# A change to a kernel

A Trainium2 kernel in raw Bass. Each change is traced through the code before it is run; then its result is given, and at the end why.

## The inputs

From the reference program:

~~~python
D_MODEL = 1024
BATCH = 1
SEQ = 1024
DEPTH = 1
DEC_BATCH = 8
DEC_SEQ = 4
PAST_LEN = 8192
PAGE_SIZE = 128
GROUP_DIM = 64
W_A = 6 * GROUP_DIM
W_B = 4 * GROUP_DIM
W_C = 6 * GROUP_DIM
D_MIX = W_A + W_B + W_C
D_IN = 2 * W_A + W_B + 3 * W_C
CONV_A_WIDTH = 31
CONV_A_HIST = CONV_A_WIDTH - 1
POOL_WINDOWS = (2, 4, 8, 16)
POOL_GROUP = W_B // len(POOL_WINDOWS)
POOL_HIST = max(POOL_WINDOWS) - 1
CONV_C_WIDTH = 3
CONV_C_HIST = CONV_C_WIDTH - 1
N_EXPERT_GROUPS = 4
EXPERTS_PER_GROUP = 4
N_EXPERTS = N_EXPERT_GROUPS * EXPERTS_PER_GROUP
TOP_K = 2
D_EXPERT = 512
LN_EPS = 1e-5
DEEPNORM_ALPHA = (2 * DEPTH) ** 0.25
DEEPNORM_BETA = (8 * DEPTH) ** -0.25
kernel_name = 'hybrid_conv_pool_shortconv_hiermoe_step'
_drawn_inputs = setup_inputs
def setup_inputs(seed: int = 0) -> dict:
    key = jax.random.key(seed)
    ks = jax.random.split(key, 32)
    f = jnp.float32
    nrm = lambda k, shape, s: jax.random.normal(k, shape, f) * s
    L = DEPTH
    return {
        'x_prompt': nrm(ks[0], (BATCH, SEQ, D_MODEL), 1.0),
        'x_sample': nrm(ks[1], (DEC_BATCH, DEC_SEQ, D_MODEL), 1.0),
        'state_conv_a': nrm(ks[2], (L, DEC_BATCH, CONV_A_HIST, W_A), 0.5),
        'state_pool_b': nrm(ks[3], (L, DEC_BATCH, POOL_HIST, W_B), 1.0),
        'state_conv_c': nrm(ks[4], (L, DEC_BATCH, CONV_C_HIST, W_C), 0.5),
        'w_in': nrm(ks[5], (L, D_MODEL, D_IN), D_MODEL ** -0.5),
        'b_in': nrm(ks[6], (L, D_IN), 0.02),
        'conv_a_w': nrm(ks[7], (L, CONV_A_WIDTH, W_A), CONV_A_WIDTH ** -0.5),
        'conv_a_b': nrm(ks[8], (L, W_A), 0.02),
        'ln_a_g': 1.0 + nrm(ks[9], (L, W_A), 0.02),
        'ln_a_b': nrm(ks[10], (L, W_A), 0.02),
        'w_pool': nrm(ks[11], (L, len(POOL_WINDOWS), POOL_GROUP, POOL_GROUP), POOL_GROUP ** -0.5),
        'pool_scale': 1.0 + nrm(ks[12], (L, W_B), 0.1),
        'conv_c_w': nrm(ks[13], (L, CONV_C_WIDTH, W_C), CONV_C_WIDTH ** -0.5),
        'w_out': nrm(ks[14], (L, D_MIX, D_MODEL), DEEPNORM_BETA * D_MIX ** -0.5),
        'b_out': nrm(ks[15], (L, D_MODEL), 0.02),
        'ln1_g': 1.0 + nrm(ks[16], (L, D_MODEL), 0.02),
        'ln1_b': nrm(ks[17], (L, D_MODEL), 0.02),
        'w_router_group': nrm(ks[18], (L, D_MODEL, N_EXPERT_GROUPS), D_MODEL ** -0.5),
        'b_router_group': nrm(ks[19], (L, N_EXPERT_GROUPS), 0.01),
        'w_router_expert': nrm(ks[20], (L, D_MODEL, N_EXPERTS), D_MODEL ** -0.5),
        'b_router_expert': nrm(ks[21], (L, N_EXPERTS), 0.01),
        'w_gate': nrm(ks[22], (L, N_EXPERTS, D_MODEL, D_EXPERT), D_MODEL ** -0.5),
        'w_up': nrm(ks[23], (L, N_EXPERTS, D_MODEL, D_EXPERT), D_MODEL ** -0.5),
        'w_down': nrm(ks[24], (L, N_EXPERTS, D_EXPERT, D_MODEL), DEEPNORM_BETA * D_EXPERT ** -0.5),
        'ln2_g': 1.0 + nrm(ks[25], (L, D_MODEL), 0.02),
        'ln2_b': nrm(ks[26], (L, D_MODEL), 0.02),
    }
def setup_inputs(seed=0):
    import zlib
    import numpy as np
    out = dict(_drawn_inputs(seed))
    spreads = {}
    factors = {'conv_a_b': 4.577,
     'ln_a_g': 20.035,
     'ln_a_b': 41.254,
     'b_out': 11.719,
     'b_router_group': 22.072,
     'b_router_expert': 20.41,
     'ln2_g': 21.992,
     'ln2_b': 21.958,
     'pool_scale': 3.786,
     'state_conv_c': 2.714}
    for name, (base, spread) in spreads.items():
        noise = np.random.default_rng([zlib.crc32(name.encode()), seed]).standard_normal(out[name].shape)
        drawn = base * np.exp(spread * noise) if base else spread * noise
        out[name] = __import__('jax').numpy.asarray(drawn.astype(out[name].dtype))
    for name, factor in factors.items():
        out[name] = (out[name] * factor).astype(out[name].dtype)
    return out
~~~

## The kernel

This version passes the check below. Parts that the changes do not touch are left out, as marked.

~~~python
from contextlib import ExitStack
import concourse.bass as bass
from concourse import mybir
F32 = mybir.dt.float32
F32R = mybir.dt.float32r
BF16 = mybir.dt.bfloat16
I32 = mybir.dt.int32
U32 = mybir.dt.uint32
ALU = mybir.AluOpType
ACT = mybir.ActivationFunctionType
AX = mybir.AxisListType.X
ds = bass.ds
P = 128
D = 1024
SEQ, DECB, DECT = 1024, 8, 4
NS = DECB * DECT
TOK = SEQ + NS
KD = D // P
NT = (TOK + P - 1) // P
GRP = TOK // 3
LASTP = SEQ - 2 * GRP
WA, WB, WC = 384, 256, 384
CA, CB, CC = WA // P, WB // P, WC // P
D_IN = 2 * WA + WB + 3 * WC
NCH = D_IN // P
TAPS, HA = 31, 30
HB = 15
HC = 2
NG, EPG = 4, 4
NE = NG * EPG
F = 512
KF = F // P
# ... lines 33 to 39 stand in the diff
         + [b for c in range(CC) for b in (BLK_CG + c, BLK_H + c)] + [BLK_BG + c for c in range(CC)])
LA, LAS = HA + SEQ, HA + DECT
EXTA = CA * (LA + DECB * LAS)
LB, LBS = HB + SEQ, HB + DECT
LC, LCS = HC + SEQ, HC + DECT
OFF_B = 2 * 2 * D
OFF_C = OFF_B + CB * (LB + DECB * LBS)
OFF_STAGE = OFF_C + CC * (LC + DECB * LCS)
OFF_BC = 4 * 2 * D
RAWW = OFF_BC + 3 * D
class Tally:
    def __init__(self, sem):
        self.sem, self.n = sem, 0
    def __call__(self, ins, by=1):
        ins.then_inc(self.sem, by)
        self.n = self.n + by
        return self.n
def build(nc, x_prompt, x_sample, st_a, st_b, st_c, w_in, b_in, conv_a_w, conv_a_b, ln_a_g, ln_a_b,
          w_pool, pool_scale, conv_c_w, w_out, b_out, ln1_g, ln1_b, w_rg, b_rg, w_re, b_re,
# ... lines 59 to 64 stand in the diff
        def sb(name, shape, dt):
            return ctx.enter_context(nc.sbuf_tensor(name, shape, dt))
        sems = {}
        def S(name):
            if name not in sems:
                sems[name] = ctx.enter_context(nc.semaphore(name))
            return sems[name]
        BIG = sb("BIG", [P, 2 * KD * TOK], F32R)
        WD = sb("WD", [P, 2 * KF * D], F32R)
        TH = sb("TH", [P, 3 * D], F32R)
        RAW = sb("RAW", [P, RAWW], F32)
        MIX = sb("MIX", [P, KD * TOK], F32)
        F2 = sb("F2", [P, 4 * TOK], F32)
        C = sb("C", [P, 912], F32)
        TRI = sb("TRI", [P, 2, P], BF16)
        NTI = sb("NTI", [P, 2 * NE + 1], I32)
# ... lines 81 to 90 left out
        wrt = const(KD * (NG + NE))
        brt = const(NG + NE)
        winv, wmin, tpos, rcnt = const(CB), const(CB), const(HB + 1), const(CB * (HB + 1))
        epsc, zc = const(1), const(1)
        def pcol(block):
            return pcB[:, block:block + 1] if isinstance(block, int) else pcB[:, ds(block, 1)]
        COL_CB, COL_G, COL_B, COL_PS, COL_CW = NCH, NCH + 3, NCH + 6, NCH + 9, NCH + 11
        xT = BIG[:, :].rearrange("p (s k t) -> p s k t", s=2, k=KD)
        wo = (BIG[:, :].rearrange("p (s x) -> p s x", s=2)[:, :, 0:KD * D].rearrange("p s (k n) -> p s k n", k=KD))
        win = WD[:, 0:4 * D].rearrange("p (q s k m) -> p q s k m", q=2, s=2, k=KD)
        mhl = WD[:, 4 * D:8 * D].rearrange("p (q s k m) -> p q s k m", q=2, s=2, k=KD)
        wd = WD[:, :].rearrange("p (s k n) -> p s k n", s=2, k=KF)
        xe = TH[:, 0:2 * D].rearrange("p (s k m) -> p s k m", s=2, k=KD)
        he = TH[:, 2 * D:3 * D].rearrange("p (s k m) -> p s k m", s=2, k=KF)
# ... lines 105 to 112 left out
        unit = [RAW[:, u * 2 * D:(u + 1) * 2 * D] if u < 4 else MIX[:, (u - 4) * 2 * D:(u - 3) * 2 * D]
                for u in range(6)]
        bc_g1, bc_b1, bc_bo = (RAW[:, OFF_BC + i * D:OFF_BC + (i + 1) * D] for i in range(3))
        mix = MIX[:, :].rearrange("p (c t) -> p c t", c=KD)
        gs = F2[:, 0:TOK]
        xrow = ([F2[:, 0:D], F2[:, TOK:TOK + D]] + [MIX[:, (2 + i) * D:(3 + i) * D] for i in range(NT - 3)]
                + [RAW[:, OFF_STAGE:OFF_STAGE + D]])
        wraw = [F2[:, 2 * TOK:2 * TOK + D], F2[:, 2 * TOK + D:2 * TOK + 2 * D]]
        trow = [F2[:, i * TOK:i * TOK + D] for i in range(3)]
        x1T = F2[:, 3 * TOK:3 * TOK + D].rearrange("p (k m) -> p k m", k=KD)
        moff = [4 * D]
# ... lines 124 to 128 left out
        def bank(b, n=512, rows=P):
            return PS[0:rows, b, 0:n]
# ... lines 131 to 140 left out
        it = mx(NTAB)
# ... lines 142 to 146 left out
        OHB = mx(2 * NT * NE).rearrange("p (k i e) -> p k i e", k=2, i=NT)
        OH1, OH2 = (OHB[:, k].rearrange("p i (g j) -> p i g j", g=NG) for k in range(2))
        prod = mx(NT * NE).rearrange("p (i g j) -> p i g j", i=NT, g=NG)
        Mb = mx(NT * NE // 2).bitcast(BF16).rearrange("p (i e) -> p i e", i=NT)
        ntf, inc, exc, ci, ci2 = (mx(NE) for _ in range(5))
# ... lines 152 to 155 left out
        oht = RAW[:, OFF_BC + NT * P:OFF_BC + NT * (P + 2 * NTAB)].bitcast(BF16
                  ).rearrange("p (k i h m) -> p k i h m", k=2, i=NT, h=2)
        ohe = RAW[:, OFF_BC + NT * (P + 2 * NTAB):OFF_BC + NT * (P + 4 * NTAB)
                  ].rearrange("p (k i m) -> p k i m", k=2, i=NT)
        tabf = mx(2 * NTAB)
        table = mx(NTAB).bitcast(U32)
        idxc = mx(1).bitcast(U32)
        diag = mx(4 * P).rearrange("p (q c m) -> p q c m", q=2, c=2)
        carrier = mx(4)
        xg, yrow, hid = F2[:, 0:D], F2[:, TOK:TOK + D], F2[:, 2 * TOK:2 * TOK + F]
        x1c = [RAW[:, i * D:(i + 1) * D] for i in range(8)] + [RAW[:, OFF_BC:OFF_BC + D]]
        bc_g2, bc_b2 = RAW[:, OFF_BC + D:OFF_BC + 2 * D], RAW[:, OFF_BC + 2 * D:OFF_BC + 3 * D]
        yg = [MIX[:, i * D:(i + 1) * D] for i in range(4)] + [F2[:, i * TOK:i * TOK + D] for i in range(4)]
# ... lines 169 to 191 left out
        def misc_ready(eng, name):
            eng.wait_ge(S("misc_done"), job_no[name] + 1)
        def taps(eng, c, n, w_of, bias, P_, S_, out, sem, base):
            for j in range(n):
                parts = [(out[:, ds(c, 1), h * 512:(h + 1) * 512],
                          P_[:, ds(c, 1), j + h * 512:j + (h + 1) * 512]) for h in range(2)]
                parts.append((out[:, ds(c, 1), SEQ:].rearrange("p a (b t) -> p (a b) t", b=DECB),
                              S_[:, ds(c, 1), :, j:j + DECT].rearrange("p a b t -> p (a b) t")))
                for h, (o, a) in enumerate(parts):
                    if j == 0 and bias is not None:
                        ins = eng.tensor_scalar(o, a, w_of(j), bias, ALU.mult, ALU.add)
                    elif j == 0:
                        ins = eng.tensor_scalar(o, a, w_of(j), None, ALU.mult)
                    else:
                        eng.wait_ge(sem, base + 3 * (j - 1) + h + 1)
# ... lines 207 to 231 stand in the diff
            eng.wait_ge(S("counts_ready"), 3)
            def one(e, splits):
                first, last = first_last(eng, e)
                with eng.If(first < last):
                    with eng.Fori(first, last) as t:
                        tile(t, e, False)
                tile(last, e, splits)
            with eng.Fori(0, NE - 1) as e:
                one(e, True)
            one(NE - 1, False)
        def load_unit(sp, e, u):
# ... lines 243 to 252 stand in the diff
            eng.wait_ge(S("mix_hi"), i + 1)
            eng.tensor_tensor(mhl[:, i % 2, 1, :, 0:M], mix[:, :, i * P:i * P + M],
                               mhl[:, i % 2, 0, :, 0:M].bitcast(F32), ALU.subtract).then_inc(S("mix_lo"), 1)
        def wo_lo(eng, u):
            eng.wait_ge(S("wo_hi"), u + 1)
            eng.tensor_tensor(unit_parts(u)[1], unit_raw(u), unit_parts(u)[0].bitcast(F32), ALU.subtract
                              ).then_inc(S("wo_lo"), 1)
        block = ctx.enter_context(nc.Block())
        @block.sync
        def _(sp):
            def load_x(i):
                sp.dma_start(xrow[i][0:rows_of(i)], xs if i == NT - 1 else xp[i * P:(i + 1) * P, :]
                             ).then_inc(S(f"x_rows{i}"), 16)
            def load_w(n, q, block_):
                src = w_in[0, :, ds(block_ * P, P)].rearrange("(k p) m -> p k m", p=P)
                sp.dma_start(wraw[q].rearrange("p (k m) -> p k m", k=KD), src).then_inc(S(f"win_raw{q}"), 16)
# ... lines 269 to 275 left out
            for src in (b_in, conv_a_b, ln_a_g, ln_a_b, pool_scale):
                n = src.shape[1] // P
                sp.dma_start(vec_rows[at:at + n, 1, :], src[0].rearrange("(c p) -> c p", p=P)
# ... lines 279 to 291 left out
            with sp.Fori(1, CA) as c:
                win_pair(2 * c, BLK_VAL + c, BLK_GATE + c)
            win_pair(N_U, BLK_U, BLK_U + 1)
            with sp.Fori(0, CC) as c:
# ... lines 296 to 303 left out
            def load_wo(u):
                sp.dma_start(unit_raw(u), w_out[0, u * 2 * P:(u + 1) * 2 * P, :].rearrange("(k p) n -> p k n", p=P)
# ... lines 306 to 329 left out
            for dst, src in ((bc_bo, b_out), (bc_g1, ln1_g), (bc_b1, ln1_b)):
                sp.dma_start(dst, src[0:1, :].to_broadcast((P, D))).then_inc(S("ln1_rows"), 16)
# ... lines 332 to 343 left out
                    sp.wait_ge(S("x1_turned"), i + 1)
                    load_t(i + 3)
                if i == 0:
                    for u in range(4):
                        sp.wait_ge(S("wo_lo"), u + 1)
                        load_unit(sp, 0, u)
            sp.wait_ge(S("mix_lo"), NT)
            for u in (4, 5):
                load_unit(sp, 0, u)
            def load_expert(e):
                for u in range(6):
                    wait_lo(sp, e - 1, u)
                    load_unit(sp, e, u)
# ... lines 357 to 367 stand in the diff
                M = rows_of(i)
                sp.dma_start(x1c[i][0:M], x1_dram[i * P:i * P + M, :]).then_inc(S(f"x1_back{i}"), 16)
            sp.dma_start(bc_g2, ln2_g[0:1, :].to_broadcast((P, D))).then_inc(S("ln2_rows"), 16)
            sp.dma_start(bc_b2, ln2_b[0:1, :].to_broadcast((P, D))).then_inc(S("ln2_rows"), 16)
            for i in range(NT):
                sp.wait_ge(S("out_ready"), i + 1)
                sp.dma_start(ys if i == NT - 1 else yp[i * P:(i + 1) * P, :], x1c[i][0:rows_of(i)]
                             ).then_inc(S("stored"), 16)
            sp.wait_ge(S("stored"), 16 * NT)
        @block.gpsimd
        def _(pool):
            own = Tally(S("pool_setup"))
            def then(ins):
# ... lines 381 to 385 left out
            own(pool.memset(epsc, EPS))
# ... lines 387 to 394 left out
            def win_lo(n, q):
                pool.wait_ge(S("win_hi"), n + 1)
                pool.tensor_tensor(win[:, q, 1], wraw[q].rearrange("p (k m) -> p k m", k=KD),
                                   win[:, q, 0].bitcast(F32), ALU.subtract).then_inc(S("win_lo"), 1)
            def gate_mul(m, n, P_, S_, c, hist):
                pool.wait_ge(S("projected"), n)
                pool.wait_ge(S("history_in"), 4)
                p_, s_ = P_[:, ds(c, 1), hist:hist + SEQ], S_[:, ds(c, 1), :, hist:hist + DECT]
# ... lines 403 to 414 left out
            pool.dma_start(wrt.rearrange("p (k c) -> p k c", k=KD)[:, :, NG:NG + NE],
                           w_re[0].rearrange("(k p) c -> p k c", p=P)).then_inc(S("router_in"), 16)
            pool.dma_start(brt[:, 0:NG], b_rg[0:1, :].to_broadcast((P, NG))).then_inc(S("router_in"), 16)
            pool.dma_start(brt[:, NG:], b_re[0:1, :].to_broadcast((P, NE))).then_inc(S("router_in"), 16)
            with pool.Fori(0, CA) as c:
# ... lines 420 to 424 left out
            def window_sum(c, i):
# ... lines 426 to 430 left out
                sums(pool.tensor_tensor(t[i % 2][:, lo:LB], a[:, lo:LB], a[:, lo - step:LB - step], ALU.add))
                sums(pool.tensor_tensor(u[i % 2][:, :, lo:LBS], b[:, :, lo:LBS], b[:, :, lo - step:LBS - step],
                                        ALU.add))
            def minus_token(c):
# ... lines 435 to 444 left out
                pool.tensor_tensor(m[:, 0:SEQ], m[:, 0:SEQ], bP[:, c, HB:], ALU.subtract).then_inc(S("pooled"), 1)
                ms = m[:, SEQ:].rearrange("p (b t) -> p b t", b=DECB)
                pool.tensor_tensor(ms, ms, bS[:, c, :, HB:], ALU.subtract).then_inc(S("pooled"), 1)
            def short_conv(c):
                o, p1, p2 = prods[c]
                pool.wait_ge(S("tap_products"), c + 1)
                pool.tensor_tensor(o, o, p1, ALU.add).then_inc(S("short_conv"), 1)
                pool.wait_ge(S("short_conv"), 2 * c + 1)
                pool.tensor_tensor(o, o, p2, ALU.add).then_inc(S("short_conv"), 1)
# ... lines 454 to 483 left out
            own2 = Tally(S("route_consts"))
            for i in range(NT - 1):
                M = rows_of(i)
                r = trow[(i + 2) % 3][0:M]
                if i + 2 < NT:
                    mix_lo(pool, i + 2)
                else:
                    pool.wait_ge(S("mix_lo"), NT)
                    for dst, n, base, step, mult in ((ig, P, 0, 1, 0), (it, NTAB, 0, 1, 0), (tokid[:, 0:NT], NT, 0, P, 0),
                                                     (tokid[:, NT:], 1, 0, 0, 1), (dsc, EPG, EPG, -1, 0)):
                        own2(pool.iota(dst, [[step, n]], base=base, channel_multiplier=mult,
                                       allow_small_or_imprecise_dtypes=True))
                pool.wait_ge(S("x1_normed"), i + 1)
# ... lines 497 to 536 stand in the diff
                M = rows_of(i)
                if i >= 4 + DVE_WEIGHS:
                    pool.wait_ge(S("y_summed"), i - 4 - DVE_WEIGHS + 1)
                elif i >= 4:
                    pool.wait_ge(S("out_weighed"), i - 4 + 1)
                for c in range(2):
                    pool.indirect_dma_start(yg[2 * (i % 4) + c][0:M], None, y_dram,
                                            bass.IndirectOffsetOnAxis(ap=slot[0:M, c, i:i + 1], axis=0)
                                            ).then_inc(S(f"y_back{i % 4}"), 16)
            for i in range(4):
                gather_y(i)
            pool.wait_ge(S("ln2_rows"), 32)
            for i in range(NT - 1):
                M = rows_of(i)
# ... lines 551 to 553 left out
                if i in POOL_SCALES:
                    pool.wait_ge(S("out_normed"), i + 1)
                    pool.tensor_tensor(x1c[i][0:M], x1c[i][0:M], bc_g2[0:M], ALU.mult).then_inc(S("out_scaled_pool"), 1)
                    pool.wait_ge(S("out_scaled_pool"), POOL_SCALES.index(i) + 1)
                else:
                    pool.wait_ge(S("out_scaled"), DVE_SCALES.index(i) + 1)
                pool.tensor_tensor(x1c[i][0:M], x1c[i][0:M], bc_b2[0:M], ALU.add).then_inc(S("out_ready"), 1)
        @block.scalar
        def _(act):
            def win_hi(n, q):
                act.wait_ge(S(f"win_raw{q}"), 16 * ((n - q) // 2 + 1) if isinstance(n, int) else (n - q) * 8 + 16)
                act.activation(win[:, q, 0], wraw[q].rearrange("p (k m) -> p k m", k=KD), ACT.Copy
                               ).then_inc(S("win_hi"), 1)
            win_hi(0, 0)
            def x_hi(i, q, M):
                act.wait_ge(S("x_turned"), i + 1)
                for h in range(2):
                    act.activation(xT[:, 0, 4 * h:4 * h + 4, ds(i * P, M)],
                                   bank(2 * q + h).rearrange("p (k m) -> p k m", k=4)[:, :, 0:M], ACT.Copy
                                   ).then_inc(S("x_hi"), 1)
            with act.Fori(0, 2) as i:
# ... lines 575 to 586 left out
            def to_ext(n, q, col_, P_, S_, c, hist, func=ACT.Identity):
                evacuate(n, q, col_, func,
                         lambda a, m: P_[:, ds(c, 1), hist + a:hist + a + m].rearrange("p a t -> p (a t)"),
                         S_[:, ds(c, 1), :, hist:hist + DECT].rearrange("p a b t -> p (a b) t"))
# ... lines 591 to 602 left out
            with act.Fori(1, CA) as c:
# ... lines 604 to 607 left out
            def window_scale(c):
                act.wait_ge(S("window_sums"), 4 if c == 0 else 12)
                m = mix[:, CA + c]
                for h in range(2):
                    r = slice(64 * h, 64 * h + 64)
                    w = winv[r, c:c + 1]
                    act.activation(m[r, HB + 1:SEQ], wsum_p[h][r, 2 * HB + 1:LB], ACT.Copy, scale=w)
                    mm = act.activation(m[r, SEQ:].rearrange("p (b t) -> p b t", b=DECB), wsum_s[h][r, :, HB:],
                                        ACT.Copy, scale=w)
                mm.then_inc(S("window_scaled"), 1)
            def tap_products(c):
# ... lines 619 to 621 left out
                for j in range(3):
                    w = pcol(COL_CW + j * CC + c)
                    act.activation(prods[c][j][:, 0:SEQ], cP[:, c, j:j + SEQ], ACT.Copy, scale=w)
                    mm = act.activation(prods[c][j][:, SEQ:].rearrange("p (b t) -> p b t", b=DECB),
                                        cS[:, c, :, j:j + DECT], ACT.Copy, scale=w)
# ... lines 627 to 640 left out
            def state_out(name, dst, rows, n, sem):
                misc_ready(act, name)
                act.activation(dst[0:rows], bank(MB[name], n, rows), ACT.Copy).then_inc(S(sem), 1)
# ... lines 644 to 647 left out
            for name, h, dst, rows in (("b01", 0, out_b[:, 0, :], nb0 * LBS), ("b01", 1, out_b[:, 1, :], (DECB - nb0) * LBS),
                                       ("b2", 0, out_b[:, 2, :], HB)):
                act.activation(dst[0:rows], bank(MB[name], 512, rows)[:, h * WB:(h + 1) * WB], ACT.Copy
                               ).then_inc(S("state_out_bc"), 1)
            state_out("a3", out_ap, HA, WA, "state_out_bc")
            for c in range(CB):
                for g in range(3):
                    misc_ready(act, f"p{c}{g}")
                    act.activation(mix[:, CA + c, g * GRP:(g + 1) * GRP], bank(MB[f"p{c}{g}"], GRP), ACT.Copy,
# ... lines 657 to 669 left out
            def deviation(g):
                misc_ready(act, f"v{g}")
                act.activation(stdev[g], bank(MB[f"v{g}"], GRP), ACT.Sqrt, bias=epsc, scale=1.0 / WA
# ... lines 673 to 686 left out
            def wo_hi(u):
                act.wait_ge(S("xT_used" if u < 3 else "multiplied"), u + 1 if u < 3 else NCH)
                act.wait_ge(S(f"wo_raw{u}"), 16)
                act.activation(unit_parts(u)[0], unit_raw(u), ACT.Copy).then_inc(S("wo_hi"), 1)
            def mix_hi(i):
                M = rows_of(i)
                act.activation(mhl[:, i % 2, 0, :, 0:M], mix[:, :, i * P:i * P + M], ACT.Copy).then_inc(S("mix_hi"), 1)
# ... lines 694 to 698 left out
            act.wait_ge(S("swished"), 3 * CA)
            act.wait_ge(S("pool_out"), 6)
            act.wait_ge(S("short_done"), 3 * CC)
            mix_hi(0)
            wo_hi(2)
            wo_hi(3)
            mix_hi(1)
            def turn_copy(i):
                M = rows_of(i)
                act.wait_ge(S("x1_turned"), i + 1)
                act.wait_ge(S("routed"), i)
                act.activation(x1T[:, :, 0:M], PS[:, 4:6, :].rearrange("p b (k m) -> p (b k) m", k=4)[:, :, 0:M],
                               ACT.Copy).then_inc(S("x1T_ready"), 1)
# ... lines 712 to 718 stand in the diff
                    act.wait_ge(S("out_multiplied"), i + 1)
                    mix_hi(i + 2)
                if i == NT - 1:
                    act.wait_ge(S("out_multiplied"), NT)
                    hi_unit(0, 0)
                act.wait_ge(S("stats1"), i + 1)
                act.activation(sd[i % 2][0:M], mv[i % 2][0:M, 1:2], ACT.Sqrt, bias=epsc[0:M]).then_inc(S("stdev1"), 1)
                if i == NT - 1:
                    turn_copy(i - 1)
                act.wait_ge(S("norm1"), 2 * (i + 1))
                r = trow[(i + 2) % 3][0:M]
                act.activation(r, r, ACT.Identity, bias=nmr[i % 2][0:M], scale=rstd[i % 2][0:M]
                               ).then_inc(S("x1_normed"), 1)
# ... lines 732 to 743 left out
            def xe_hi(t):
                act.wait_ge(S("xe_turned"), t + 1)
                act.activation(xe[:, 0], PS[:, 2:4, :].rearrange("p b (k m) -> p (b k) m", k=4), ACT.Copy
                               ).then_inc(S("xe_hi"), 1)
            for h, sem in enumerate(("half_turned", "xe_turned")):
                act.wait_ge(S(sem), 1)
                act.activation(xe[:, 0, 4 * h:4 * h + 4], bank(2 + h).rearrange("p (k m) -> p k m", k=4), ACT.Copy
                               ).then_inc(S("half_hi" if h == 0 else "xe_hi"), 1)
            def tile(t, e, last):
                act.wait_ge(S("first_half"), t + 1)
                act.activation(hid[:, 0:256], bank(0)[:, 0:256], ACT.Silu).then_inc(S("silu_done"), 1)
                act.wait_ge(S("hid_turned"), 2 * t + 1)
                act.activation(he[:, 0, 0:2, :], bank(4)[:, 0:256].rearrange("p (k m) -> p k m", k=2), ACT.Copy
                               ).then_inc(S("he_hi"), 1)
                if last:
                    for u in (0, 1):
                        act.wait_ge(S("unit_used"), 6 * t + u + 1)
                        hi_unit(e + 1, u)
                act.wait_ge(S("unit_used"), 6 * t + 4)
                act.activation(hid[:, 256:512], bank(1)[:, 0:256], ACT.Silu).then_inc(S("silu_done"), 1)
                xe_hi(t + 1)
                act.wait_ge(S("hid_turned"), 2 * t + 2)
                act.activation(he[:, 0, 2:4, :], bank(4)[:, 256:512].rearrange("p (k m) -> p k m", k=2), ACT.Copy
                               ).then_inc(S("he_hi"), 1)
                if last:
# ... lines 769 to 775 stand in the diff
                        hi_unit(e + 1, u)
            expert_tiles(act, tile)
            def diagonals(i):
                for c in range(2):
                    act.activation(diag[:, i % 2, c], ident, ACT.Copy, scale=wgt[:, c, i:i + 1]
                                   ).then_inc(S("diag_made"), 1)
            diagonals(DVE_WEIGHS)
            diagonals(DVE_WEIGHS + 1)
            for i in range(NT):
                M = rows_of(i)
                act.wait_ge(S(f"x1_back{i}"), 16)
                act.activation(x1c[i][0:M], x1c[i][0:M], ACT.Copy, scale=ALPHA).then_inc(S("x1_alpha"), 1)
            for i in range(NT):
# ... lines 789 to 793 left out
                act.activation(sd[i % 2][0:M], mv[i % 2][0:M, 1:2], ACT.Sqrt, bias=epsc[0:M]).then_inc(S("stdev2"), 1)
# ... lines 795 to 798 left out
        def _(dve):
# ... lines 800 to 811 left out
            def x_lo(i, q, M):
                for h in range(2):
                    dve.wait_ge(S("x_hi"), 2 * i + h + 1)
                    dve.tensor_tensor(xT[:, 1, 4 * h:4 * h + 4, ds(i * P, M)],
                                      bank(2 * q + h).rearrange("p (k m) -> p k m", k=4)[:, :, 0:M],
                                      xT[:, 0, 4 * h:4 * h + 4, ds(i * P, M)].bitcast(F32), ALU.subtract
                                      ).then_inc(S("x_lo"), 1)
            with dve.Fori(0, 2) as i:
# ... lines 820 to 834 left out
            def conv_a(c):
                dve.wait_ge(S("gate_mul"), 2 * (c + 1))
                taps(dve, c, TAPS, lambda j: pcA[:, ds(j * CA + c, 1)], pcol(COL_CB + c), aP, aS, mix,
                     S("conv_taps"), 3 * TAPS * c)
            with dve.Fori(0, CA) as c:
                conv_a(c)
            for g in range(3):
                misc_ready(dve, f"m{g}")
                for c in range(CA):
                    m = mix[:, c, g * GRP:(g + 1) * GRP]
                    dve.scalar_tensor_tensor(m, bank(MB[f"m{g}"], GRP), -1.0 / WA, m, ALU.mult, ALU.add
# ... lines 846 to 853 left out
            def short_mul(c):
                dve.wait_ge(S("multiplied"), N_BG + c + 1)
                dve.wait_ge(S("short_conv"), 2 * (c + 1))
                for g in range(3):
                    m = mix[:, 5 + c, g * GRP:(g + 1) * GRP]
                    dve.scalar_tensor_tensor(m, bank(3 * (c % 2) + g, GRP), pcol(BLK_BG + c), m, ALU.add, ALU.mult
# ... lines 860 to 885 left out
            def logits(i):
                M = rows_of(i)
                dve.wait_ge(S("routed"), i + 1)
                dve.tensor_tensor(L[0:M, i, :], bank(6, NG + NE, M), brt[0:M], ALU.add).then_inc(S("logits"), 1)
            for i in range(NT):
# ... lines 891 to 893 left out
                dve.scalar_tensor_tensor(r, r, ALPHA, bc_bo[0:M], ALU.mult, ALU.add).then_inc(S("residual"), 1)
                dve.wait_ge(S("residual"), i + 1)
                dve.wait_ge(S("out_multiplied"), i + 1)
                for h in range(2):
                    dve.tensor_tensor(r[:, h * 512:(h + 1) * 512], bank(2 * (i % 2) + h, rows=M),
                                      r[:, h * 512:(h + 1) * 512], ALU.add).then_inc(S("out_taken"), 1)
                dve.wait_ge(S("out_taken"), 2 * (i + 1))
                if i >= 2:
                    dve.wait_ge(S("x1_normed"), i - 1)
                stats(i, r, "1")
                scales(i, "1")
                if i > 1:
                    logits(i - 2)
            dve.wait_ge(S("x1_normed"), NT)
            dve.wait_ge(S("x1_scaled"), NT - 1)
            dve.tensor_tensor(r, r, bc_g1[0:M], ALU.mult).then_inc(S("x1_scaled"), 1)
            logits(NT - 2)
# ... lines 911 to 917 stand in the diff
                dve.wait_ge(step.sem, step(ins))
            def over(a, n):
                return a.rearrange("p (i o) -> p i o", o=1).to_broadcast((P, NT, n))
            def last4(a):
                return a.rearrange("p (o c) -> p o c", o=1).to_broadcast((P, NT, NG))
            dve.wait_ge(S("logits"), NT)
            dve.wait_ge(S("logits_cleared"), 1)
            dve.wait_ge(S("route_consts"), 5)
            G, E = L[:, :, 0:NG], L[:, :, NG:]
            def first_max(v, top, eq, ohv, m):
                do(dve.tensor_reduce(top, v, AX, ALU.max))
                do(dve.tensor_tensor(eq, v, over(top, NG), ALU.is_equal))
                do(dve.tensor_tensor(eq, eq, last4(dsc), ALU.mult))
# ... lines 931 to 935 left out
            dve.tensor_tensor(gd, G, over(gmax, NG), ALU.subtract).then_inc(S("logits_less"), 1)
            do(dve.tensor_tensor(prod, E.rearrange("p i (g j) -> p i g j", g=NG),
                                 ohg.rearrange("p i (g o) -> p i g o", o=1).to_broadcast((P, NT, NG, EPG)), ALU.mult))
            do(dve.tensor_reduce(esel, prod.rearrange("p i g j -> p i j g"), AX, ALU.add))
            first_max(esel, v1, eq, oh1, m9)
            do(dve.scalar_tensor_tensor(esel2, oh1, -3.0e38, esel, ALU.mult, ALU.add))
            first_max(esel2, v2, eq, oh2, m9)
            dve.tensor_tensor(dv, v2, v1, ALU.subtract).then_inc(S("logits_less"), 1)
# ... lines 944 to 947 left out
            do(dve.tensor_tensor(Mb, flat[0], flat[1], ALU.add))
# ... lines 949 to 951 left out
            counts_ps = bank(7)[:, NT * NE:(NT + 1) * NE]
            ciI, ci2I = ci.bitcast(I32), ci2.bitcast(I32)
            do(dve.tensor_scalar(ciI, counts_ps, float(P - 1), None, ALU.add))
            do(dve.tensor_scalar(ci2I, ciI, 7, None, ALU.logical_shift_right))
            do(dve.tensor_scalar(ntf, ci2I, 1.0, None, ALU.max))
            do(dve.tensor_tensor_scan(inc, ones[:, 0:NE], ntf, 0.0, ALU.mult, ALU.add))
            do(dve.tensor_tensor(exc, inc, ntf, ALU.subtract))
            dve.tensor_copy(NTI[:, 0:NE], exc).then_inc(S("counts_ready"), 1)
            dve.tensor_scalar(NTI[:, NE:2 * NE], inc, -1.0, None, ALU.add).then_inc(S("counts_ready"), 1)
            dve.tensor_scalar(NTI[:, 2 * NE:], inc[:, NE - 1:], -1.0, float(YT), ALU.mult, ALU.add
                              ).then_inc(S("counts_ready"), 1)
            ri, rhi, rlo, rlf, tcol, slf = r18
            rk = bank(7, NT * NE).rearrange("p (i e) -> p i e", i=NT)
            key = prod.rearrange("p i g j -> p i (g j)")
            do(dve.scalar_tensor_tensor(key, exc.rearrange("p (o e) -> p o e", o=1).to_broadcast((P, NT, NE)), float(P),
                                        rk, ALU.mult, ALU.add))
            do(dve.tensor_tensor(OHB, OHB, key.rearrange("p (k i) e -> p k i e", k=1).to_broadcast((P, 2, NT, NE)),
                                 ALU.mult))
            do(dve.tensor_reduce(slf, OHB, AX, ALU.add))
# ... lines 971 to 978 left out
            four = (P, 2, NT, NTAB)
# ... lines 980 to 982 left out
                                                                                   ).to_broadcast(four), ALU.mult))
            do(dve.tensor_scalar(oht[:, :, :, 1, :], ohe, tokid[:, NT:], None, ALU.mult))
            for c in range(2):
                dve.tensor_tensor(ohp[:, c], ig.rearrange("p (i m) -> p i m", i=1).to_broadcast((P, NT, P)),
                                  rlf[:, c].rearrange("p (i m) -> p i m", m=1).to_broadcast((P, NT, P)),
                                  ALU.is_equal).then_inc(S("one_hot"), 1)
            dve.wait_ge(S("exps"), 2)
            do(dve.tensor_reduce(gsum, ge, AX, ALU.add))
            do(dve.reciprocal(gp, gsum))
            do(dve.tensor_scalar(rs, ex, 1.0, None, ALU.add))
            do(dve.reciprocal(rs, rs))
            do(dve.tensor_tensor(wgt[:, 0], rs, gp, ALU.mult))
            do(dve.tensor_tensor(wgt[:, 1], wgt[:, 0], ex, ALU.mult))
# ... lines 996 to 1001 stand in the diff
                                  xe[:, 0].bitcast(F32), ALU.subtract).then_inc(S("xe_lo"), 1)
            for h, sem in enumerate(("half_hi", "xe_hi")):
                dve.wait_ge(S(sem), 1)
# ... lines 1005 to 1010 stand in the diff
                    v = hid[:, h * 256:(h + 1) * 256]
                    dve.tensor_tensor(v, v, bank(h)[:, 256:512], ALU.mult).then_inc(S("hidden"), 1)
                def he_lo(h):
                    dve.wait_ge(S("he_hi"), 2 * t + h + 1)
                    dve.tensor_tensor(he[:, 1, 2 * h:2 * h + 2, :],
                                      bank(4)[:, h * 256:(h + 1) * 256].rearrange("p (k m) -> p k m", k=2),
                                      he[:, 0, 2 * h:2 * h + 2, :].bitcast(F32), ALU.subtract).then_inc(S("he_lo"), 1)
                hidden(0)
                he_lo(0)
# ... lines 1020 to 1029 stand in the diff
            dve.wait_ge(S("ln2_rows"), 32)
            def finish(i):
                M = rows_of(i)
                dve.wait_ge(S("out_normed"), i + 1)
                dve.tensor_tensor(x1c[i][0:M], x1c[i][0:M], bc_g2[0:M], ALU.mult).then_inc(S("out_scaled"), 1)
            for i in range(NT):
                M = rows_of(i)
                o = x1c[i][0:M]
                dve.wait_ge(S("x1_alpha"), i + 1)
                if i < DVE_WEIGHS:
                    dve.wait_ge(S(f"y_back{i}"), 32)
                    for c in range(2):
                        dve.scalar_tensor_tensor(o, yg[2 * i + c][0:M], wgt[0:M, c, i:i + 1], o, ALU.mult, ALU.add
# ... lines 1043 to 1045 left out
                else:
                    dve.wait_ge(S("y_summed"), i - DVE_WEIGHS + 1)
                    dve.tensor_tensor(o, o, PS[0:M, 2 * (i % 2):2 * (i % 2) + 2, :].rearrange("p b n -> p (b n)"),
                                      ALU.add).then_inc(S("out_weighed"), 1)
# ... lines 1050 to 1059 left out
            dve.tensor_tensor(x1c[NT - 1][0:NS], x1c[NT - 1][0:NS], bc_b2[0:NS], ALU.add).then_inc(S("out_ready"), 1)
        @block.tensor
        def _(pe):
            def turn(out, in_, n):
                return pe.transpose(out, in_, ident[0:n, 0:n])
            pe.wait_ge(S("ident_ready"), 2)
            for i in range(NT):
# ... lines 1067 to 1070 left out
                for c in range(KD):
                    mm = turn(bank(2 * q + c // 4)[:, (c % 4) * P:(c % 4) * P + M], xrow[i][0:M, c * P:(c + 1) * P], M)
# ... lines 1073 to 1086 left out
            def turn_small():
                pe.wait_ge(S("vectors_in"), 16 * 7)
                turn(bank(4, TAPS * CA), vec_rows[0:TAPS * CA, 0, :], TAPS * CA).then_inc(S("small_turned"), 1)
                turn(bank(4)[:, P:P + 37], vec_rows[0:37, 1, :], 37).then_inc(S("small_turned"), 1)
                pe.wait_ge(S("states_in"), 16 * 4)
                for h in range(2):
                    for c in range(CA):
                        mm = turn(bank(5 + h)[:, c * 120:(c + 1) * 120], hist_a[0:120, h, c * P:(c + 1) * P], 120)
                    mm.then_inc(S("small_turned"), 1)
                for c in range(CB):
                    mm = turn(bank(7)[:, c * 120:(c + 1) * 120], hist_b[0:120, c * P:(c + 1) * P], 120)
                mm.then_inc(S("small_turned"), 1)
                for c in range(CC):
                    mm = turn(bank(7)[:, 256 + c * 16:256 + (c + 1) * 16], hist_c[0:16, c * P:(c + 1) * P], 16)
# ... lines 1101 to 1106 left out
            with pe.Fori(1, (N_BG) // 2) as i:
# ... lines 1108 to 1116 left out
            def summed(name, src):
                o = job(name)
                for c in range(CA):
                    mm = pe.matmul(o[:, 0:GRP], ones, src(c), start=(c == 0), stop=(c == CA - 1))
                mm.then_inc(S("misc_done"), 1)
            def turn_rows(name, *srcs, chunks):
                o = job(name)
                for h, src in enumerate(srcs):
                    for c in range(chunks):
                        r = src(c)
                        mm = turn(o[0:r.shape[1], (h * chunks + c) * P:(h * chunks + c + 1) * P], r, P)
# ... lines 1128 to 1167 left out
            def route(i):
# ... lines 1169 to 1173 left out
                for c in range(KD):
                    mm = pe.matmul(bank(6, NG + NE, M), x1T[:, c, 0:M], wrt[:, c * 20:(c + 1) * 20],
                                   start=(c == 0), stop=(c == KD - 1))
                mm.then_inc(S("routed"), 1)
            def turn_x1(i):
# ... lines 1179 to 1182 left out
                for c in range(KD):
                    mm = turn(bank(4 + c // 4)[:, (c % 4) * P:(c % 4) * P + M],
# ... lines 1185 to 1208 left out
            rk = bank(7, NT * NE)
            mflat = Mb.rearrange("p i e -> p (i e)")
            pe.matmul(rk, TRI[:, 0, :], mflat, start=True, stop=False, skip_group_check=True)
            for i in range(NT - 1):
                n = NT - 1 - i
                pe.matmul(rk.rearrange("p (i e) -> p i e", i=NT)[:, i + 1:, :], TRI[:, 1, :],
                          Mb[:, i:i + 1, :].to_broadcast((P, n, NE)), start=False, stop=(i == NT - 2),
                          skip_group_check=True)
            for i in range(NT):
                mm = pe.matmul(bank(7)[:, NT * NE:(NT + 1) * NE], TRI[:, 1, :], Mb[:, i, :],
                               start=(i == 0), stop=(i == NT - 1), skip_group_check=True)
            mm.then_inc(S("ranked"), 1)
            for c in range(2):
                pe.wait_ge(S("one_hot"), c + 1)
                for i in range(NT):
                    M = rows_of(i)
                    mm = pe.matmul(bank(6, 2 * NTAB), ohp[0:M, c, i], oht[0:M, c, i].rearrange("p h m -> p (h m)"),
                                   start=(c + i == 0), stop=(c == 1 and i == NT - 1))
            mm.then_inc(S("table_sum"), 1)
            def turn_xe(t):
                pe.wait_ge(S("rows_in"), 16 * t + 16)
                for c in range(KD):
                    mm = turn(bank(2 + c // 4)[:, (c % 4) * P:(c % 4 + 1) * P], xg[:, c:D:KD], P)
# ... lines 1232 to 1238 stand in the diff
                mm = turn(bank(2 + c // 4)[:, (c % 4) * P:(c % 4 + 1) * P], xg[:, c:D:KD], P)
                if c == KD // 2 - 1:
                    mm.then_inc(S("half_turned"), 1)
            mm.then_inc(S("xe_turned"), 1)
            def tile(t, e, last):
                pe.wait_ge(S("xe_lo"), t + 1)
                for h in range(2):
                    for c in range(KD):
                        if h == 0 and c % 2 == 0:
                            wait_lo(pe, e, c // 2)
                        for xs_, ws in ((0, 0), (0, 1), (1, 0)):
                            w = wo[:, ws, c, :].rearrange("p (s f) -> p s f", s=2)[:, :, h * 256:(h + 1) * 256]
                            mm = pe.matmul(bank(h), xe[:, xs_, c, :], w, start=(c == 0 and xs_ + ws == 0),
# ... lines 1252 to 1261 left out
                pe.wait_ge(S("y_copied"), t + 1)
# ... lines 1263 to 1289 left out
_INS = ["x_prompt", "x_sample", "state_conv_a", "state_pool_b", "state_conv_c", "w_in", "b_in", "conv_a_w",
        "conv_a_b", "ln_a_g", "ln_a_b", "w_pool", "pool_scale", "conv_c_w", "w_out", "b_out", "ln1_g", "ln1_b",
        "w_router_group", "b_router_group", "w_router_expert", "b_router_expert", "w_gate", "w_up", "w_down",
        "ln2_g", "ln2_b"]
_OUTS = [(1, SEQ, D), (DECB, DECT, D), (1, 1, HA, WA), (1, DECB, HA, WA), (1, 1, HB, WB), (1, DECB, HB, WB),
         (1, 1, HC, WC), (1, DECB, HC, WC)]
def kernel(**inputs):
# ... lines 1297 to 1302 left out
    for name in _INS:
        a = _np.ascontiguousarray(inputs[name])
        arrays[f"in_{name}"] = a
        args.append(nc.dram_tensor(f"in_{name}", a.shape, _mybir.dt.from_np(a.dtype), kind="ExternalInput").ap())
    for i, shape in enumerate(_OUTS):
        args.append(nc.dram_tensor(f"out_{i}", shape, _mybir.dt.float32, kind="ExternalOutput").ap())
# ... lines 1309 to 1311 left out
~~~

## The check

Each version is built for the chip and then run in the instruction-level simulator with its race detector on. The run must end, and the outputs must be finite and agree with the reference within bounds. A version can fail by a data race, a semaphore race, a deadlock, NaN or inf, wrong values, a read of memory that it has not written, or a refusal by the build. The simulator fills memory that was never written with NaN and refuses most reads of bytes that still belong to an earlier tile. The race detector takes semaphore waits and drains, with what follows from them, as order. Queue order serves between TensorE's matmuls and transposes, except in the row-tile case below; on another engine it does not order a compute instruction's write after an earlier compute instruction's read, whatever the distance. It also counts as data races, when nothing orders them, two engines on one PSUM bank and 32-partition quadrant, reads included; two matmuls from different row tiles of one tiling mode into one bank and quadrant; and two Pool instructions in which different Q7 cores both read or both write the same 16 partitions, the cores being counted from each operand's start partition. A wait on an engine's compute instruction covers its earlier compute instructions. Most reads of SBUF or PSUM bytes last written under another tensor's name are refused, padding included.

## Change 1, to the kernel above

~~~diff
--- before.py
+++ after.py
@@ -33,7 +33,7 @@
 EPS = 1e-5
 ALPHA = 2.0 ** 0.25
 MAXT = (2 * TOK + NE * (P - 1)) // P
-NTAB = MAXT + 2
+NTAB = MAXT + 3
 YT = MAXT + 1
 BLK_VAL, BLK_GATE, BLK_U, BLK_BG, BLK_CG, BLK_H = 0, CA, 2 * CA, 2 * CA + CB, 2 * CA + CB + CC, 2 * CA + CB + 2 * CC
 ORDER = ([b for c in range(CA) for b in (BLK_VAL + c, BLK_GATE + c)] + [BLK_U, BLK_U + 1]
@@ -59,6 +59,7 @@
           w_gate, w_up, w_down, ln2_g, ln2_b, y_p, y_s, na_p, na_s, nb_p, nb_s, nc_p, nc_s):
     x1_dram = nc.dram_tensor("x1_rows", (TOK, D), F32).ap()
     y_dram = nc.dram_tensor("expert_rows", (YT * P, D), F32).ap()
+    first_dram = nc.dram_tensor("first_store", (P, 4), F32).ap()
     xp, xs = x_prompt[0], x_sample.rearrange("b t d -> (b t) d")
     yp, ys = y_p[0], y_s.rearrange("b t d -> (b t) d")
     with ExitStack() as ctx:
@@ -207,25 +208,28 @@
                         ins = eng.scalar_tensor_tensor(o, a, w_of(j), o, ALU.mult, ALU.add)
                     ins.then_inc(sem, 1)
         N_U, N_C, N_BG = 2 * CA, 2 * CA + CB, 2 * CA + CB + 2 * CC
-        LO_MOST, LO_REST = (0, 2, 3, 4), (1, 5)
         DVE_WEIGHS = 3
         POOL_SCALES = (1, 4)
         DVE_SCALES = tuple(i for i in range(NT) if i not in POOL_SCALES)
-        def lo_sem(u):
-            return S("unit_lo_most" if u in LO_MOST else "unit_lo_rest")
         def wait_lo(eng, e, u):
-            units = LO_MOST if u in LO_MOST else LO_REST
-            eng.wait_ge(lo_sem(u), len(units) * e + units.index(u) + 1)
+            eng.wait_ge(S("unit_lo"), 6 * e + u + 1)
         def lo_unit(eng, e, u):
-            h, l = unit_parts(u)
+            _h, l = unit_parts(u)
             eng.wait_ge(S("unit_hi"), 6 * e + u + 1)
-            eng.tensor_tensor(l, unit_raw(u), h.bitcast(F32), ALU.subtract).then_inc(lo_sem(u), 1)
+            eng.tensor_tensor(by_row(u, l), raw_rows(u), by_row(u, unit_parts(u)[0].bitcast(F32)), ALU.subtract
+                              ).then_inc(S("unit_lo"), 1)
         def unit_parts(u):
             if u < 4:
                 return wo[:, 0, 2 * u:2 * u + 2, :], wo[:, 1, 2 * u:2 * u + 2, :]
             return wd[:, 0, 2 * (u - 4):2 * (u - 3), :], wd[:, 1, 2 * (u - 4):2 * (u - 3), :]
         def unit_raw(u):
             return unit[u].rearrange("p (k n) -> p k n", k=2)
+        def raw_rows(u):
+            if u < 4:
+                return unit[u].rearrange("p (s k f) -> p k s f", s=2, k=2)
+            return unit_raw(u)
+        def by_row(u, part):
+            return part.rearrange("p k (s f) -> p k s f", s=2) if u < 4 else part
         def first_last(eng, e):
             return [eng.value_load(NTI[0:1, ds(e + h * NE, 1)], min_val=0, max_val=MAXT - 1) for h in range(2)]
         def expert_tiles(eng, tile):
@@ -243,10 +247,11 @@
             if u < 4:
                 for h, w in enumerate((w_gate, w_up)):
                     src = w[0, ds(e, 1)].rearrange("a (p k) f -> p (a k) f", p=P)[:, 2 * u:2 * u + 2, :]
-                    sp.dma_start(unit_raw(u)[:, :, h * F:(h + 1) * F], src).then_inc(S(f"unit_raw{u}"), 16)
+                    sp.dma_start(unit[u][:, h * D:(h + 1) * D].rearrange("p (k f) -> p k f", k=2), src
+                                 ).then_inc(S(f"unit_raw{u}"), 16)
             else:
                 v = u - 4
-                src = w_down[0, ds(e, 1), v * 2 * P:(v + 1) * 2 * P, :].rearrange("a (k p) n -> p (a k) n", p=P)
+                src = w_down[0, ds(e, 1), v * 2 * P:(v + 1) * 2 * P, :].rearrange("a (p k) n -> p (a k) n", k=2)
                 sp.dma_start(unit_raw(u), src).then_inc(S(f"unit_raw{u}"), 16)
         def mix_lo(eng, i):
             M = rows_of(i)
@@ -357,11 +362,11 @@
             load_expert(1)
             sp.wait_ge(S("counts_ready"), 3)
             sp.wait_ge(S("x1_stored"), 16 * NT)
+            with sp.Fori(2, NE) as e:
+                load_expert(e)
             _first, last = first_last(sp, NE - 1)
             with sp.Fori(last + 1, YT) as t:
                 sp.dma_start(y_dram[ds(t * P, P), :], x1_dram[0:P, :]).then_inc(S("rest_filled"), 16)
-            with sp.Fori(2, NE) as e:
-                load_expert(e)
             for u in range(6):
                 wait_lo(sp, NE - 1, u)
             for i in range(NT):
@@ -497,40 +502,39 @@
                 pool.tensor_tensor(r, r, bc_g1[0:M], ALU.mult).then_inc(S("x1_scaled"), 1)
                 pool.wait_ge(S("x1_scaled"), i + 1)
                 pool.tensor_tensor(r, r, bc_b1[0:M], ALU.add).then_inc(S("x1_ready"), 1)
-            pool.memset(carrier[:, 0:1], 0.0).then_inc(S("y_free"), 1)
-            pool.memset(carrier[:, 1:2], 0.0).then_inc(S("y_copied"), 1)
+            pool.memset(carrier[:, 0:4], 0.0).then_inc(S("y_copied"), 1)
+            pool.wait_ge(S("y_copied"), 1)
+            pool.dma_start(first_dram, carrier).then_inc(S("y_stored"), 16)
+            def index(t):
+                pool.tensor_copy(idxc, table[:, ds(t, 1)]).then_inc(S("index_copied"), 1)
             def gather(t):
-                pool.tensor_copy(idxc, table[:, ds(t, 1)]).then_inc(S("index_copied"), 1)
                 pool.wait_ge(S("index_copied"), t + 1)
                 pool.tensor_tensor(carrier[:, 0:1], epsc, epsc, ALU.add)
                 pool.indirect_dma_start(xg, None, x1_dram, bass.IndirectOffsetOnAxis(ap=idxc, axis=0)
                                         ).then_inc(S("rows_in"), 16)
-            for u in (0, 2, 3, 4):
-                lo_unit(pool, 0, u)
             pool.wait_ge(S("table_ready"), 1)
+            index(0)
             pool.wait_ge(S("x1_stored"), 16 * NT)
             gather(0)
-            pool.wait_ge(S("unit_lo_rest"), 1)
-            lo_unit(pool, 0, 5)
+            pool.wait_ge(S("rows_in"), 16)
+            index(1)
             pool.wait_ge(S("xe_turned"), 1)
             gather(1)
+            pool.wait_ge(S("rows_in"), 32)
+            index(2)
             def tile(t, e, last):
-                if last:
-                    lo_unit(pool, e + 1, LO_REST[0])
                 pool.wait_ge(S("xe_turned"), t + 2)
                 gather(t + 2)
                 pool.wait_ge(S("y_copied"), t + 2)
                 pool.dma_start(y_dram[ds(t * P, P), :], yrow).then_inc(S("y_stored"), 16)
-                if last:
-                    lo_unit(pool, e + 1, LO_REST[1])
-                pool.wait_ge(S("y_stored"), 16 * t + 16)
-                pool.tensor_tensor(carrier[:, 1:2], epsc, epsc, ALU.add).then_inc(S("y_free"), 1)
+                pool.wait_ge(S("rows_in"), 16 * t + 48)
+                index(t + 3)
             pool.wait_ge(S("counts_ready"), 3)
             _first, last = first_last(pool, NE - 1)
             rest = pool.value_load(NTI[0:1, 2 * NE:], min_val=1, max_val=YT)
             expert_tiles(pool, tile)
             pool.wait_ge(S("rest_filled"), 16 * rest)
-            pool.wait_ge(S("y_stored"), 16 * last + 16)
+            pool.wait_ge(S("y_stored"), 16 * last + 32)
             pool.wait_ge(S("rows_in"), 16 * last + 48)
             pool.tensor_tensor(carrier[:, 2:3], epsc, epsc, ALU.add)
             def gather_y(i):
@@ -712,7 +716,7 @@
             def hi_unit(e, u):
                 h, _l = unit_parts(u)
                 act.wait_ge(S(f"unit_raw{u}"), (32 if u < 4 else 16) * (e + 1))
-                act.activation(h, unit_raw(u), ACT.Copy).then_inc(S("unit_hi"), 1)
+                act.activation(by_row(u, h), raw_rows(u), ACT.Copy).then_inc(S("unit_hi"), 1)
             for i in range(NT):
                 M = rows_of(i)
                 if i + 2 < NT:
@@ -769,7 +773,7 @@
                     for u in (2, 3):
                         hi_unit(e + 1, u)
                 act.wait_ge(S("unit_used"), 6 * t + 6)
-                act.wait_ge(S("y_free"), t + 1)
+                act.wait_ge(S("y_stored"), 16 * t + 16)
                 act.activation(yrow, PS[:, 5:7, :].rearrange("p b n -> p (b n)"), ACT.Copy).then_inc(S("y_copied"), 1)
                 if last:
                     for u in (4, 5):
@@ -911,7 +915,7 @@
             dve.wait_ge(S("x1_scaled"), NT)
             dve.wait_ge(S("x1_ready"), NT - 1)
             dve.tensor_tensor(r, r, bc_b1[0:M], ALU.add).then_inc(S("x1_ready"), 1)
-            lo_unit(dve, 0, 1)
+            lo_unit(dve, 0, 0)
             logits(NT - 1)
             step = Tally(S("route_steps"))
             def do(ins):
@@ -996,6 +1000,8 @@
             dve.wait_ge(S("table_sum"), 1)
             do(dve.tensor_copy(tabf, bank(6, 2 * NTAB)))
             dve.tensor_tensor(table, tabf[:, 0:NTAB], tabf[:, NTAB:], ALU.add).then_inc(S("table_ready"), 1)
+            lo_unit(dve, 0, 1)
+            lo_unit(dve, 0, 2)
             def xe_lo(t):
                 dve.wait_ge(S("xe_hi"), t + 1)
                 dve.tensor_tensor(xe[:, 1], PS[:, 2:4, :].rearrange("p b (k m) -> p (b k) m", k=4),
@@ -1005,6 +1011,8 @@
                 ins = dve.tensor_tensor(xe[:, 1, 4 * h:4 * h + 4], bank(2 + h).rearrange("p (k m) -> p k m", k=4),
                                         xe[:, 0, 4 * h:4 * h + 4].bitcast(F32), ALU.subtract)
             ins.then_inc(S("xe_lo"), 1)
+            for u in (3, 4, 5):
+                lo_unit(dve, 0, u)
             def tile(t, e, last):
                 def hidden(h):
                     dve.wait_ge(S("silu_done"), 2 * t + h + 1)
@@ -1020,10 +1028,12 @@
                 if last:
                     lo_unit(dve, e + 1, 0)
                 hidden(1)
+                if last:
+                    lo_unit(dve, e + 1, 1)
                 he_lo(1)
                 xe_lo(t + 1)
                 if last:
-                    for u in (2, 3, 4):
+                    for u in (2, 3, 4, 5):
                         lo_unit(dve, e + 1, u)
             expert_tiles(dve, tile)
             dve.memset(carrier[:, 3:4], 0.0).then_inc(S("tiles_left"), 1)
@@ -1232,7 +1242,7 @@
                 mm.then_inc(S("xe_turned"), 1)
             def turn_hid(h):
                 for c in (2 * h, 2 * h + 1):
-                    mm = turn(bank(4)[:, c * P:(c + 1) * P], hid[:, c * P:(c + 1) * P], P)
+                    mm = turn(bank(4)[:, c * P:(c + 1) * P], hid[:, h * 256 + c % 2:(h + 1) * 256:2], P)
                 mm.then_inc(S("hid_turned"), 1)
             pe.wait_ge(S("rows_in"), 16)
             for c in range(KD):
~~~

### Trace

1. The hunks in order.
 - `NTAB` goes from MAXT + 2 to MAXT + 3, which widens `it`, `tabf`, `table`, `oht`, `ohe` and the bank 6 sum.
 - `first_dram` is a new (P, 4) DRAM tensor.
 - `unit_lo` replaces `unit_lo_most` and `unit_lo_rest`. `by_row` and `raw_rows` are new views.
 - `load_unit` lays units 0 to 3 out as (s k f), and loads `w_down` with rows as (p k).
 - SP puts `load_expert(2..15)` before the rest fill.
 - On Pool, the `y_free` memset goes, `carrier[:, 0:4]` is zeroed and stored to `first_dram` on `y_stored`, `index(t)` leaves `gather`, and all `lo_unit` calls leave.
 - On scalar, `hi_unit` uses row views, and `y_stored` replaces `y_free`.
 - On vector, all `lo_unit` calls arrive.
 - On tensor, `turn_hid` takes every second column of `hid`.

2. Table size. MAXT = (2112 + 2032) // 128 = 32, so NTAB = 35. The one-hot area ends at OFF_BC + 9·(128 + 140) = OFF_BC + 2412, inside the 3072 columns there. `oht` holds 2·9·2·35 = 1260 bf16, which is 630 words, and its slice is 9·70 = 630. `MIX` use grows by four columns. That total cannot be formed from the printed lines, and the growth is small. Bank 6 takes 70 columns. The largest index is `index(t + 3)` at t = 31, column 34, which is inside 35. The last gather uses t + 2 = 33, as before.

3. Weight layout. For u < 4 the raw buffer holds gate in columns 0 to 1023 and up in 1024 to 2047, each as (k f). `raw_rows` reads it as p k s f, and `by_row` splits each part's 1024 columns as (s f), so element (k, s, f) meets (k, s, f). PE's `w` view splits `wo[:, ws, c, :]` the same way. The contraction row is p·8 + c, and `xg[:, c:D:KD]` gives that row.

 For the down projection, `(a...) (p k)` with k=2 puts row 256v + 2p + k on partition p, chunk 2v + k. `hid[:, h * 256 + c % 2:(h + 1) * 256:2]` gives 128 columns at 256h + 2p + c%2, and chunk c = 2h + c%2 matches it. The values agree.

4. Does `unit_lo` count in order? Vector issues for expert 0 the units 0, then 1 and 2, then 3, 4 and 5. In a last tile it issues 0, 1, then 2 to 5. `wait_lo` asks for 6e + u + 1, and one engine increments in just that order. `unit_hi` is likewise 6e + u + 1, and scalar's visible order within a tile is 0, 1, then 2, 3, then 4, 5. Scalar's first-expert lines, 732 to 743, are left out. Each low part is written after its high part, and the high part waits on `unit_used` where that is printed, so PE has finished with the old unit.

5. Can the moved low units stall the loop? In a last tile vector stops at units 4 and 5 until scalar passes `act.wait_ge(S("y_stored"), 16 * t + 16)`. At t = 0 that is the first store. At t = 5 it is 96, which is the first store plus tiles 0 to 4. Pool stores tile 4 after `y_copied` 6, which scalar gave in its own tile 4. Pool's `rows_in` wait needs only its own gather. No cycle follows. SP's fill now comes after `load_expert(15)`, whose waits are met during expert 14. Pool waits for `rest_filled` only after its tiles.

6. `y_stored` and `y_copied`. The memset makes `y_copied` 1, so PE's wait for t + 1 at t = 0 is met. The store of tile t waits for `y_copied` t + 2, which scalar raises only after `y_stored` 16t + 16, so consecutive stores never overlap on the semaphore. The final total is 16·(last + 2), and Pool waits for 16·last + 32, the same number. No semaphore race appears here.

7. `idxc`. `index(1)` follows `rows_in` 16, the end of the DMA that reads column 0's indices. `index(2)` follows 32. `index(t + 3)` follows 16t + 48, which is gather t + 2. Each overwrite is ordered after the DMA that read the bytes.

8. `carrier` now has a reader. Pool issues:
 `pool.memset(carrier[:, 0:4], 0.0).then_inc(S("y_copied"), 1)`
 `pool.wait_ge(S("y_copied"), 1)`
 `pool.dma_start(first_dram, carrier).then_inc(S("y_stored"), 16)`
 The DMA's read of the memset is ordered by that wait. The next write of the bytes is in `gather(0)`:
 `pool.tensor_tensor(carrier[:, 0:1], epsc, epsc, ALU.add)`
 Column 0 is among the four columns the DMA reads on all 128 partitions. Is the write held until the DMA has read?

9. Between the two, Pool waits for `table_ready` 1, `x1_stored` 144 and `index_copied` 1. `table_ready` comes from vector's routing chain, `x1_stored` from the x1 rows being stored, and `index_copied` from Pool's own copy. Before the write in `gather(0)`, the end of the new DMA can show only in `y_stored`. The printed first wait on it is scalar's in `tile`, at t = 0, which needs PE's work on tile 0 and so lies after `gather(0)`.

 Could a left-out line wait on `y_stored` earlier? Before the change, `y_stored` rose only inside Pool's `tile`, so an unchanged wait on it before tile 0 would have hung the passing version. None can exist ahead of `table_ready`. The Trainium skill's page on DMA says that the completion semaphore is the ordering a kernel author has. Issue on the Pool queue starts the transfer and does not finish it, and a later Pool compute instruction does not wait for it.

10. The distance in time, long as routing is, does not count as order for the detector. `gather(1)` writes column 0 again, behind the wait for `rows_in` 16. The later writes to columns 2 and 3 come after scalar's tile 0 wait and are covered. In the old code no DMA read `carrier`, so its writes met no reader there.

11. Weighing. Layout, table size, unit counts, index overwrites and store counts hold on the printed lines. One fault stands: the DMA read of `carrier` for `first_dram` against Pool's write of `carrier[:, 0:1]` in `gather(0)`, with nothing ordering them on any schedule. The values would stay right, since `first_dram` is never read. The forecast is a data race in SBUF on `carrier`, reported at `gather(0)`.

Verdict before the run: it fails with a data race (chance of passing: 9 in 100).

### Result

The version failed with a data race.

~~~text
RaceCondition: Single-core race (core 0)
WRITE(MIX) without proper synchronization with prior op READ(MIX) that updates y_stored to 16, but this WRITE only waited on y_stored >= 0. The prior op is SDMA packets on SWDGE queue 0 (qPoolDynamic) engines 0,1,2,3,4,5,6,7,8,9,10,11,12,13,14,15 (#8 on engine 0).
Prior Instruction I-589 :  PL DMACopy wait:S[y_copied]>=1 out=[dt.float32@first_store_set:[[4, 128], [1, 4]]] in=[dt.float32@MIX_set+6125:[[8448, 128], [1, 4]]] queue=qPoolDynamic mode=Copy oob_is_err=True cce_op=AluOpType.bypass single_packet=False ant_dge_precooked=False  update:S[y_stored]+=16
Current Instruction I-594 :  PL TensorTensor wait:S[index_copied]>=1 out=[dt.float32@MIX_set+6125:[[8448, 128], [1, 1]]] in=[dt.float32@C_set+874:[[912, 128], [1, 1]], dt.float32@C_set+874:[[912, 128], [1, 1]]] op=AluOpType.add 
~~~

## Trying a fix

Steps 8 and 9 found it. I-589 is the store of `carrier` to `first_dram`, reading four columns from MIX+6125 and raising `y_stored` by 16. I-594 is the write of `carrier[:, 0:1]` in `gather(0)`, which waits on `index_copied` and has waited on `y_stored` only for 0. Pool must wait for 16 first.

~~~diff
--- before.py
+++ after.py
@@ -516,4 +516,5 @@
             index(0)
             pool.wait_ge(S("x1_stored"), 16 * NT)
+            pool.wait_ge(S("y_stored"), 16)
             gather(0)
             pool.wait_ge(S("rows_in"), 16)
~~~

The wait puts the writes of column 0 in `gather(0)` and `gather(1)` after the whole store. It cannot stall, since that store was issued earlier on Pool and needs only `y_copied` 1. Tile 0's store is issued after the wait, so the count of 16 is unambiguous, and no later total changes. The remaining risk is a fault that the early stop hid, in the moved low units, the index copies or the left-out scalar lines. Chance of passing: 88 in 100.

The patched version passed the check.

The pass confirms that the wait for `y_stored` 16 closes the race and that no further fault shows; the patched version was not run on a chip. The patch cures the fault and keeps the whole change. It gives up overlap between the first store and `gather(0)`, whose indirect DMA is now held as well. The same wait directly after the first store would also order the write.

## Why change 1 failed

The rule comes from the Trainium skill's page on DMA: the completion semaphore is the ordering a kernel author has, so a compute instruction's write of bytes that an earlier DMA reads has to be ordered after that read, by a wait or a drain from which its completion follows.

In the passing kernel the write of `carrier[:, 0:1]` met no printed DMA reading `carrier`; its `y_copied` memset fed no store.

On a chip the hazard is real by that rule, yet the harm is small: the printed code does not read `first_dram`, so a late read would only put another value in a scratch tensor. Not run.

The trace in hindsight. Steps 8 and 9 decided it: the four-column source against the one-column write, with `y_stored` first waited on by scalar at tile 0.

One clause of step 5 is loose: `load_expert(15)` waits for expert 14's low units, which vector makes in its own last tile of expert 13, while PE may already be at expert 14. The step's conclusion, that no cycle follows, is unaffected. The counts recompute: MAXT 4144 // 128 = 32, NTAB 35, 9·268 = 2412, `oht` 1260 bf16 or 630 words, last index column 34, `x1_stored` 144, `y_stored` 96 at t = 5.

Step 9's argument about left-out lines is sound as inference, and the message agrees with it. Steps 4 and 5 lean partly on left-out scalar lines. The patched version's pass leaves layout, unit counts and index overwrites unfaulted in the simulator. The trace named no second fault, and none showed.

To carry over. When a change adds a DMA that reads a tile, check that each later compute write to the bytes it reads, on the issuing engine too, is ordered after that DMA's full increment.
